# A change to a kernel

A Trainium2 kernel in raw Bass. Each change is traced through the code before it is run; then its result is given, and at the end why.

## The inputs

From the reference program:

~~~python
D_MODEL = 1024
BATCH = 1
SEQ = 1024
DEPTH = 1
ROPE_THETA = 10000.0
NORM_EPS = 1e-6
Q_BLOCK = 128
DIFF_HEADS = 4
DIFF_HEAD_DIM = 64
DIFF_V_DIM = 2 * DIFF_HEAD_DIM
DIFF_WIDTH = DIFF_HEADS * DIFF_V_DIM
DIFF_QK_COLS = DIFF_HEADS * 2 * DIFF_HEAD_DIM
MLA_HEADS = 4
MLA_NOPE = 128
MLA_ROPE = 64
MLA_V = 128
MLA_Q_RANK = 384
MLA_KV_RANK = 256
MLA_WIDTH = MLA_HEADS * MLA_V
SPLIT_SIZES = (DIFF_QK_COLS, DIFF_QK_COLS, DIFF_WIDTH, DIFF_WIDTH,
               MLA_Q_RANK, MLA_KV_RANK, MLA_ROPE, MLA_WIDTH,
               D_MODEL, D_MODEL)
IN_COLS = sum(SPLIT_SIZES)
HEAD_DIM = 64
D_ATTN = D_MODEL // 2
D_RWKV = D_MODEL - D_ATTN
D_MIX = D_ATTN + D_RWKV
N_ATTN_HEADS = D_ATTN // HEAD_DIM
N_RWKV_HEADS = D_RWKV // HEAD_DIM
DILATED_BRANCHES = ((128, 1), (512, 4), (2048, 16))
LORA_DECAY = 32
LORA_AAA = 32
LORA_MV = 32
LORA_GATE = 96
D_FF = 4 * D_MODEL
GN_EPS = 64e-5
N_SHIFT = 3 * D_RWKV + LORA_DECAY + LORA_AAA + LORA_GATE
def setup_inputs(seed=0):
    out = dict(first_inputs(seed))
    for name, value in second_inputs(seed + 1).items():
        if name != "x":
            out[name + "_2"] = value
    return out
def setup_inputs(seed=0):
    import zlib
    import numpy as np
    out = dict(_drawn_inputs(seed))
    spreads = {}
    factors = {'diff_lambda_q1': 5.049,
     'diff_lambda_k1': 3.657,
     'diff_lambda_q2': 8.0,
     'mla_q_norm': 8.0,
     'mla_kv_norm': 8.0,
     'decay_up_2': 5.228,
     'aaa_a0_2': 3.783,
     'gn_w_2': 3.47,
     'gn_b_2': 8.0}
    for name, (base, spread) in spreads.items():
        noise = np.random.default_rng([zlib.crc32(name.encode()), seed]).standard_normal(out[name].shape)
        drawn = base * np.exp(spread * noise) if base else spread * noise
        out[name] = __import__('jax').numpy.asarray(drawn.astype(out[name].dtype))
    for name, factor in factors.items():
        out[name] = (out[name] * factor).astype(out[name].dtype)
    return out
~~~

## The kernel

This version passes the check below. Parts that the changes do not touch are left out, as marked.

~~~python
import concourse.bass as bass
from concourse import mybir
from concourse.alu_op_type import AluOpType as ALU
from contextlib import ExitStack
import math
import numpy as np
F32 = mybir.dt.float32
F32R = mybir.dt.float32r
I32 = mybir.dt.int32
ACT = mybir.ActivationFunctionType
AX = mybir.AxisListType
S = 1024
# ... lines 13 to 25 left out
        assert not self.dry or key not in self.value, key
# ... lines 27 to 29 left out
        key = key if isinstance(key, tuple) else (key,)
# ... lines 31 to 34 left out
    def then_inc(self, handle, by):
        return self
# ... lines 37 to 39 left out
    def wait_ge(self, handle, value):
        if self.e is not None and self.seen.get(handle.name, 0) < value:
            self.seen[handle.name] = value
            self.e.wait_ge(handle, value)
    def tt(self, out, a, b, op):
        return self.e.tensor_tensor(out, a, b, op) if self.e else self.none
    def ts(self, out, a, s1, op0, s2=None, op1=None):
        if not self.e:
            return self.none
        return self.e.tensor_scalar(out, a, s1, None, op0) if op1 is None else self.e.tensor_scalar(out, a, s1, s2, op0, op1)
    def stt(self, out, a, s, b, op0, op1):
        return self.e.scalar_tensor_tensor(out, a, s, b, op0, op1) if self.e else self.none
# ... lines 52 to 55 left out
    def scan(self, out, a, b, first, op0, op1):
        return self.e.tensor_tensor_scan(out, a, b, first, op0, op1) if self.e else self.none
    def copy(self, out, a):
        return self.e.tensor_copy(out, a) if self.e else self.none
    def recip(self, out, a):
        return self.e.reciprocal(out, a) if self.e else self.none
    def red(self, out, a, op):
        return self.e.tensor_reduce(out, a, AX.X, op) if self.e else self.none
    def memset(self, out, v):
        return self.e.memset(out, v) if self.e else self.none
    def act(self, out, a, f, bias=0.0, scale=1.0, acc=None):
        if not self.e:
            return self.none
        if acc is None:
            return self.e.activation(out, a, f, bias=bias, scale=scale)
        return self.e.activation(out, a, f, bias=bias, scale=scale, accum_out=acc)
    def mm(self, out, l, r, start, stop):
        return self.e.matmul(out, l, r, start=start, stop=stop) if self.e else self.none
# ... lines 74 to 79 left out
        self.lanes, self.at, self.mark, self.last = lanes, 0, {}, [None] * len(lanes)
    def restart(self):
        self.at, self.last = 0, [None] * len(self.lanes)
    def go(self, e, key, out, a, lane=None):
        key = key if isinstance(key, tuple) else (key,)
        if lane is None:
            lane = self.at
            self.at = (self.at + 1) % len(self.lanes)
        s = self.lanes[lane]
        if self.last[lane] is not None:
            e.wait_ge(*s[self.last[lane]])
        self.last[lane] = key
        self.mark[key] = (s, key)
        e.dma(out, a).then_inc(*s(*key))
    def __getitem__(self, key):
        key = key if isinstance(key, tuple) else (key,)
        if key not in self.mark:
            return self.lanes[0]["none"]
        s, key = self.mark[key]
# ... lines 99 to 101 left out
class Banks:
    def __init__(self, ids):
        self.ids, self.i = ids, -1
    def next(self):
        self.i = (self.i + 1) % len(self.ids)
        return self.ids[self.i]
class Ring:
    def __init__(self, bufs):
        self.bufs, self.i = bufs, -1
    def next(self):
        self.i = (self.i + 1) % len(self.bufs)
        return self.i, self.bufs[self.i]
def constants():
# ... lines 115 to 121 left out
    dist = (q[:, None] + 896) - np.arange(1024)[None, :]
    cnt = ((dist >= 0) & (dist <= 128)).astype(int)
# ... lines 124 to 130 stand in the diff
        m = 1 << l
# ... lines 132 to 138 stand in the diff
    c["hsel"] = hs
# ... lines 140 to 142 left out
    inv = (10000.0 ** (-np.arange(0, 64, 2, dtype=np.float64) / 64)).astype(f)
# ... lines 144 to 151 left out
class Weights:
    def __init__(self, raws, wr, w_raw, w_hi, w_lo):
        self.raws, self.wr, self.w_raw, self.w_hi, self.w_lo = raws, wr, w_raw, w_hi, w_lo
        self.plan, self.at, self.upto, self.info, self.done_by = [], {}, {}, {}, {}
    def add(self, src, K, n, slots=6, raws=3):
        self.plan.append((src, K, n, slots, raws))
    def block(self, w, c0, n, k0=0, K=8, **kw):
        self.add(w[k0 * 128:(k0 + K) * 128, c0:c0 + n].rearrange("(k p) n -> p k n", p=128), K, n, **kw)
# ... lines 160 to 166 left out
        self.at, self.upto, self.loaded, self.extra, self.extra_raw = {}, {}, 0, {}, {}
    def pump(self, anchor, force=False, times=1):
        for _ in range(times):
# ... lines 170 to 174 left out
        src, K, n, slots, raws = self.plan[self.made]
# ... lines 176 to 194 left out
    def take(self, pe, anchor):
        while self.made <= self.used:
            self.pump(anchor, force=True)
        u = self.used
        self.used += 1
        return (u, *self.parts(u))
# ... lines 201 to 206 left out
        src, K, n, _, _ = self.plan[u]
        o = 2048 * self.info[u][0]
        cut = lambda o: self.wr[:, o:o + K * n].rearrange("p (k n) -> p k n", k=K)
        return cut(o), cut(o + 1024)
    def raw(self, u):
        src, K, n, _, _ = self.plan[u]
# ... lines 213 to 223 left out
    def hi(self, act, anchor):
        for u in self.at.get(anchor, []):
            src, K, n, _, _ = self.plan[u]
# ... lines 227 to 233 left out
            act.act(self.wr[:, o:o + K * n], self.raw(u), ACT.Copy).then_inc(*self.w_hi(u))
    def lo(self, dve, anchor):
        for u in self.at.get(anchor, []):
            src, K, n, _, _ = self.plan[u]
            dve.wait_ge(*self.w_raw[self.info[u][1]][u])
            dve.wait_ge(*self.w_hi[u])
# ... lines 240 to 246 stand in the diff
    while live:
        live = [x for x in live if next(x, "end") != "end"]
def chunks(first, second, chain, norm):
    at = lambda f, t: f(t) if 0 <= t < 8 else iter(())
    for t in range(11):
        together(at(first, t), at(second, t - 1), at(chain, t - 2), at(norm, t - 3))
def program(nc, a, out):
    ctx = ExitStack()
    with ctx, nc.allow_non_contiguous_dma(reason="small vectors onto partitions"):
        def place(name, n, parts=True):
            two = None
            if parts:
                with nc.sbuf_tensor(name + "r", [128, n], F32R) as two:
                    pass
            return ctx.enter_context(nc.sbuf_tensor(name, [128, n], F32)), two
        C, _ = place("C", 3848, False)
        RAWS, _ = place("RAWS", 3072, False)
        WF, WR = place("W", 12288)
        AF, AR = place("A", 16384)
        R, RR = place("R", 16504)
        PS = ctx.enter_context(nc.psum_tensor("PS", [128, 4096], F32))
        Bk = [PS[:, 512 * b:512 * b + 512] for b in range(8)]
        junk = PS[:, 3072:4096]
        signals = []
        def signal(name, by=1):
            signals.append(Signal(ctx.enter_context(nc.semaphore(name)), by))
            return signals[-1]
        load = Loads([signal(f"load{i}", 16) for i in range(6)])
        store = Loads([signal(f"store{i}", 16) for i in range(8)])
        w_raw = [signal(f"w_raw{i}", 16) for i in range(3)]
        w_hi, w_lo, w_used = signal("w_hi"), signal("w_lo"), signal("w_used")
        mm_done, tr_done, sc_done, pv_done = signal("mm_done"), signal("tr_done"), signal("sc_done"), signal("pv_done")
        ms_sum, ms_mean, ms_root, ms_inv = signal("ms_sum"), signal("ms_mean"), signal("ms_root"), signal("ms_inv")
        scaled, t_hi, t_lo = signal("scaled"), signal("t_hi"), signal("t_lo")
        out_act, out_dve, tr_act, tr_dve = signal("out_act"), signal("out_dve"), signal("tr_act"), signal("tr_dve")
# ... lines 282 to 284 left out
        p_copied, p_moved, att_out = signal("p_copied"), signal("p_moved"), signal("att_out")
        od_square, od_sum, od_scale, od_root, od_out = (signal(n) for n in ("od_square", "od_sum", "od_scale", "od_root", "od_out"))
# ... lines 287 to 294 stand in the diff
        m_hi, m_lo, added, added_last, relu_out, squared, u_hi, u_lo = (
            signal(n) for n in ("m_hi", "m_lo", "added", "added_last", "relu_out", "squared", "u_hi", "u_lo"))
        top = [0]
        def take(n):
            top[0] += n
            return C[:, top[0] - n:top[0]]
# ... lines 301 to 307 stand in the diff
        hsel = take(2)
        invf = take(32)
        trig = take(512)
# ... lines 311 to 313 left out
        g_att = take(4)
# ... lines 315 to 320 stand in the diff
        AH = AR[:, 0:8192].rearrange("p (k s) -> p k s", k=8)
        AL = AR[:, 8192:16384].rearrange("p (k s) -> p k s", k=8)
        R0, R1, R2, R3 = (R[:, 4096 * j:4096 * j + 4096] for j in range(4))
# ... lines 324 to 326 left out
        vd = nc.dram_tensor("v_kept", [128, 4096], F32, kind="Internal").ap()
        md = nc.dram_tensor("mix_kept", [128, 4096], F32, kind="Internal").ap()
        xd3 = xd.rearrange("p (t d) -> p t d", t=8)
        vd3 = vd.rearrange("p (t d) -> p t d", t=8)
# ... lines 331 to 335 left out
        def stat(name, n):
            if name not in columns:
                at = columns.get("at", 0)
                at = 0 if at + n > 512 else at
                columns[name], columns["at"] = at, at + n
            return st[:, columns[name]:columns[name] + n]
        W = Weights([RAWS[:, 1024 * j:1024 * j + 1024] for j in range(3)], WR, w_raw, w_hi, w_lo)
# ... lines 343 to 348 left out
        W.slab(w_in, 2048, 384, raws=2)
        W.slab(w_in, 2432, 320, raws=2)
# ... lines 351 to 354 left out
        w1 = a["w_in_first_2"]
        W.slab(w1, 1024)
        for c in range(8):
            W.block(w1, 128 * c, 128)
# ... lines 359 to 367 stand in the diff
        for g in range(17):
# ... lines 369 to 374 left out
        bank = {}
        allb = Banks(list(range(8)))
        free = [[] for _ in range(8)]
        def wait_all(e, marks):
            for m in marks:
                e.wait_ge(*m)
# ... lines 381 to 405 left out
        def pe_half(pe, key, unit, m, s_, last, waits=()):
            u, wh, wl = unit
            b = bank[key] = allb.next()
            wait_all(pe, [w_lo[u]] + free[b] + list(waits))
            tok = slice(512 * s_, 512 * s_ + 512)
            for k in range(8):
                hi, lo = wh[:, k, 0:m], wl[:, k, 0:m]
                pe.mm(Bk[b][0:m, :], hi, AH[:, k, tok], k == 0, False)
                pe.mm(Bk[b][0:m, :], hi, AL[:, k, tok], False, False)
                i = pe.mm(Bk[b][0:m, :], lo, AH[:, k, tok], False, k == 7)
            i.then_inc(*mm_done(*key))
            if last:
                W.done(u, (mm_done, key))
            W.pump(key)
            return b
        def pe_plain(pe, key, n, left, right, K, waits=()):
# ... lines 422 to 428 left out
        def pe_turn(pe, key, src, n, waits, banks, freed):
            for j0 in range(0, n, 4):
                m = min(4, n - j0)
                b = bank[(*key, j0)] = banks.next()
                wait_all(pe, free[b] + waits + [load["ident"]])
                for j in range(m):
                    i = pe.tr(Bk[b][:, 128 * j:128 * j + 128], src[:, (j0 + j) * 128:(j0 + j + 1) * 128], ident)
                i.then_inc(*tr_done(*key, j0))
                free[b] = [freed(j0)]
        def turned(key, j0, n):
            m = min(4, n - j0)
            return Bk[bank.get((*key, j0), 0)][:, 0:128 * m].rearrange("p (j s) -> p j s", j=m)
        def act_turned(act, key, n, dst3, t, lo=0, scale=1.0):
            for j0 in range(0, n, 4):
                act.wait_ge(*tr_done[(*key, j0)])
                m = min(4, n - j0)
                act.act(dst3[:, lo + j0:lo + j0 + m, t * 128:(t + 1) * 128], turned(key, j0, n), ACT.Copy, scale=scale).then_inc(*tr_act(*key, j0))
# ... lines 446 to 451 left out
        def act_parts(act, key, n, t, lo=0, over=()):
# ... lines 453 to 456 left out
        def dve_parts(dve, key, n, t, lo=0, over=()):
# ... lines 458 to 503 left out
        def pe_attention(pe, name, scores, values, waits, outs=(6, 7), beside=None):
# ... lines 505 to 665 left out
        KAP, BET, KHT, RHO = (R[:, 4096 * j:4096 * j + 4096].rearrange("p (c s) -> p c s", c=4) for j in range(4))
        TR = WF[:, 4096:12288]
# ... lines 668 to 670 left out
        T1 = RAWS[:, 2048:3072]
# ... lines 672 to 682 stand in the diff
        half = [x[:, 512 * k:512 * k + 512] for x in spare for k in range(2)]
        L_, Xb, Tt, T_, Xv = ([half[2 * i], half[2 * i + 1]] for i in range(5))
        Ll = [half[10:12], half[12:14]]
        NB, KH, AB, AK = ([half[14 + 2 * i], half[15 + 2 * i]] for i in range(4))
# ... lines 687 to 689 left out
        SH = [T4[:, 256 * j:256 + 256 * j] for j in range(4)]
# ... lines 691 to 699 left out
        FO = R[:, 8192:16384].rearrange("p (t d) -> p t d", t=8)
        ubuf = [RR[:, 2048 * j:2048 * j + 2048] for j in range(4)]
        relu_buf = [trig, grow[:, 0:512]]
        WC3 = WC.rearrange("p (k c) -> p k c", k=4)
        bon3 = bon.rearrange("p (t h) -> p t h", t=8)
        halves = [slice(0, 512), slice(512, 1024)]
# ... lines 706 to 713 left out
        def at(*key):
            return bank.get(key, 0)
        def tensor(pe):
# ... lines 717 to 984 left out
            down(14)
# ... lines 986 to 1004 stand in the diff
                for t in range(8):
                    for p in range(4):
                        m = pe.mm(Bk[b][:, 2 * t:2 * t + 2], mix_sq[p][:, 128 * t:128 * t + 128], hsel, p == 0, p == 3)
                m.then_inc(*mm_done("mix", "ss"))
                free[b] = [ms_mean["mixa", "sum"]]
                yield
                for s_ in range(2):
                    b = bank["mix", "rows", s_] = allb.next()
                    wait_all(pe, free[b] + [ms_inv["mixa"]])
                    for t in range(4):
                        m = pe.tr(Bk[b][:, 128 * t:128 * t + 128], stat("ssa", 8)[:, 4 * s_ + t:4 * s_ + t + 1].to_broadcast([128, 128]), ident)
# ... lines 1016 to 1049 stand in the diff
            def crossed(b, f, start=True, stop=True):
                for j in range(4):
# ... lines 1052 to 1063 left out
            def wait_pair(b, waits=()):
                wait_all(pe, free[b] + free[b + 1] + list(waits))
            def emptied(b, mark):
# ... lines 1067 to 1081 left out
            def turn(t, l):
# ... lines 1083 to 1087 left out
                m.then_inc(*pr_pe("T", t, l))
                emptied(b, pr_act["T", t, l])
# ... lines 1090 to 1096 stand in the diff
                wait_pair(b)
                products(b, t, KHT, KAP).then_inc(*pr_pe("x", t))
# ... lines 1099 to 1449 left out
        def turn_kr(act, t):
            act_turned(act, ("kr", t), 1, kr3, t)
# ... lines 1452 to 1516 stand in the diff
                b = 2 * z
                act.wait_ge(*pr_pe["X", t, l])
                act.act(by_half(Xb[z]), duo(b), ACT.Copy).then_inc(*pr_act("X", t, l))
# ... lines 1520 to 1580 left out
        def vector(dve):
# ... lines 1582 to 1838 left out
            def finish(t):
# ... lines 1840 to 1842 left out
                dve.stt(Y, Y, ss, MASK, ALU.mult, ALU.mult).then_inc(*scaled("ffn", t))
                if t >= 6:
                    wait_all(dve, [scaled["ffn", t], load["x2", t]])
                    dve.tt(X3[t], X3[t], Y, ALU.add).then_inc(*added_last("ffn", t))
# ... lines 1847 to 1850 left out
            up(15)
# ... lines 1852 to 1884 stand in the diff
                dve.red(ssa, Bk[at("mix", "ss")][:, 0:16].rearrange("p (t h) -> p t h", t=8), ALU.add).then_inc(*ms_mean("mixa", "sum"))
                dve.wait_ge(*ms_mean["mixa", "sum"])
                dve.ts(ssa, ssa, 1.0 / 512, ALU.mult, EPS, ALU.add).then_inc(*ms_mean("mixa"))
                dve.wait_ge(*ms_root["mixa"])
                dve.recip(ssa, ssa).then_inc(*ms_inv("mixa"))
                yield
                for s_ in range(2):
                    wait_all(dve, [tr_done["mix", "rows", s_], load["g_att"]])
                    for p in range(4):
                        x = mixA[:, p, halves[s_]]
# ... lines 1895 to 1945 stand in the diff
                dve.tt(by_half(dst), duo(b), mask8(mask), ALU.mult).then_inc(*pr_dve(key, t))
            def less(t, l):
# ... lines 1948 to 1950 left out
                dve.tt(by_head(Tt[z]), now, duo(2 * z), ALU.subtract).then_inc(*pr_dve("N", t, l))
# ... lines 1952 to 1968 left out
            def second(t):
                z = t % 2
                old = [ch_pe["y", t - 2]] if t > 1 else []
# ... lines 1972 to 1984 left out
                yield
                yield
            def chain(t):
                z = t % 2
                for c in range(2):
                    n = 2 * t + c
                    o = slice(64 * c, 64 * c + 64)
                    Sn, Sx = SH[n % 4], SH[(n + 1) % 4]
                    wait_all(dve, [ch_pe["U", n], pr_act["Q", t]] + ([ch_pe["y", t - 2]] if t > 1 else []))
                    dve.tt(by_half(U_[z])[o], duo(4)[o], by_half(QS[z])[o], ALU.add).then_inc(*ch_dve("U", n))
                    yield
                    yield
                    wait_all(dve, [ch_pe["D", n], ch_dve["S", n]] + ([ch_pe["y", t - 2]] if t > 1 else []))
                    dve.tt(Sx, Bk[4][:, 0:256], Sn, ALU.add).then_inc(*ch_dve("D", n))
                    dve.wait_ge(*ch_dve["D", n])
# ... lines 2000 to 2120 left out
        def add_up(po, key, groups, bufs, t):
# ... lines 2122 to 2129 left out
            i.then_inc(*rot_half(*key))
            po.wait_ge(*rot_half[key])
# ... lines 2132 to 2189 stand in the diff
                wait_all(po, waits)
                po.tt(Ll[z][l % 2].rearrange("p (h s) -> p h s", h=8), L_[z].rearrange("p (h s) -> p h s", h=8),
                      lvl[l].unsqueeze(1).to_broadcast([128, 8, 64]), ALU.mult).then_inc(*pr_pool("lv", t, l))
# ... lines 2193 to 2228 left out
        def sync(sp):
# ... lines 2230 to 2290 left out
            for key, dst, name, c0, n in (
# ... lines 2292 to 2294 left out
                    ("k_k", kk_c, "k_k_2", 0, 512), ("k_a", ka_c, "k_a_2", 0, 512)):
# ... lines 2296 to 2302 stand in the diff
            get("dil", MASK, a["c_dil"])
# ... lines 2304 to 2318 stand in the diff
            get("mixa", MAf, md)
# ... lines 2320 to 2324 left out
            wait_all(sp, [m_lo[j, i] for j in range(4) for i in range(2)] + [store["x1", t] for t in range(8)])
# ... lines 2326 to 2358 left out
~~~

## The check

Each version is built for the chip and then run in the instruction-level simulator with its race detector on. The run must end, and the outputs must be finite and agree with the reference within bounds. A version can fail by a data race, a semaphore race, a deadlock, NaN or inf, wrong values, a read of memory that it has not written, or a refusal by the build. The simulator fills memory that was never written with NaN and refuses most reads of bytes that still belong to an earlier tile.

## Change 1, to the kernel above

~~~diff
--- before.py
+++ after.py
@@ -124,7 +124,6 @@
     cnt += (dist >= 0) & (dist % 4 == 0) & (dist <= 512)
     cnt += (dist >= 0) & (dist % 16 == 0)
     c["dil"] = np.where(cnt > 0, -np.log(np.maximum(cnt, 1)), FAR).astype(f)
-    same = (q[:, None] // 64) == (q[None, :] // 64)
     t, s_ = (q % 64)[:, None], np.arange(64)[None, :]
     masks = []
     for l in range(6):
@@ -132,7 +131,6 @@
         masks.append((t // (2 * m) == s_ // (2 * m)) & ((t // m) % 2 == 1) & ((s_ // m) % 2 == 0))
     masks += [t > s_, s_ > t, s_ >= t]
     c["masks"] = np.concatenate([x.astype(f) for x in masks] + [-masks[-1].astype(f), (t == s_).astype(f)], 1)
-    c["bones"] = same.astype(f)
     hs = np.zeros((128, 2), f)
     hs[:64, 0] = 1
     hs[64:, 1] = 1
@@ -240,7 +238,7 @@
             o = 2048 * self.info[u][0]
             hi, lo = self.wr[:, o:o + K * n], self.wr[:, o + 1024:o + 1024 + K * n]
             dve.tt(lo, self.raw(u), hi.bitcast(F32), ALU.subtract).then_inc(*self.w_lo(u))
-STREAMS = (((0, 0), (1, 0)), ((0, 1), (1, 1)), ((0, 2), (1, 2), (2, 0)), ((0, 3), (1, 3), (2, 1)), ((2, 2), (2, 3)))
+STREAMS = (((0, 0), (1, 0)), ((0, 1), (1, 1)), ((0, 2), (1, 2)), ((0, 3), (1, 3)), ((2, 0), (2, 1)), ((2, 2), (2, 3), "g"))
 N_EARLY = 2
 def together(*programs):
     live = list(programs)
@@ -287,8 +285,8 @@
         lr_mean, lr_root, lr_inv, lr_scaled, lr_pool = (signal(n) for n in ("lr_mean", "lr_root", "lr_inv", "lr_scaled", "lr_pool"))
         gated, sigmoid, weighted, merged = signal("gated"), signal("sigmoid"), signal("weighted"), signal("merged")
         zero_dve = signal("zero_dve")
-        z_out, z_diff, z_mixed, lw_done, xg_done = (signal(n) for n in ("z_out", "z_diff", "z_mixed", "lw_done", "xg_done"))
-        el_dve, el_act, el_pool = signal("el_dve"), signal("el_act"), signal("el_pool")
+        z_out, z_mixed, lw_done, xg_done = (signal(n) for n in ("z_out", "z_mixed", "lw_done", "xg_done"))
+        el_dve, el_act = signal("el_dve"), signal("el_act")
         pr_pe, pr_act, pr_dve, pr_pool = signal("pr_pe"), signal("pr_act"), signal("pr_dve"), signal("pr_pool")
         ch_pe, ch_dve, ch_out = signal("ch_pe"), signal("ch_dve"), signal("ch_out")
         gn_dve, gn_act, gn_pool, gn_last = signal("gn_dve"), signal("gn_act"), signal("gn_pool"), signal("gn_last")
@@ -301,7 +299,6 @@
         ident = take(128)
         MASK = take(1024)
         grow = take(1024)
-        bones = take(128)
         cut64 = lambda k: grow[:, 64 * k:64 * k + 64]
         lvl = [cut64(l) for l in range(6)]
         slow, supt, incl, minus_incl, ident64 = (cut64(k) for k in range(6, 11))
@@ -315,6 +312,7 @@
         posi, posf = take(8), take(8)
         lamv = take(8)
         mu_c, w0_c, a0_c, kk_c, ka_c, rk_c = take(14), take(4), take(4), take(4), take(4), take(4)
+        mu_less, ka_less = take(14), take(4)
         WC = take(64)
         bon = take(64)
         assert top[0] <= 3848
@@ -359,9 +357,11 @@
         two = dict(slots=2, raws=2)
         W.block(w1, 3072, 128, **two)
         for group in STREAMS:
-            for j, p in group:
-                W.block(w1, 1536 + 512 * j + 128 * p, 128, **two)
-        W.block(w1, 3136, 96, **two)
+            for x in group:
+                if x == "g":
+                    W.block(w1, 3136, 96, **two)
+                else:
+                    W.block(w1, 1536 + 512 * x[0] + 128 * x[1], 128, **two)
         for c in range(2):
             for j in range(4):
                 W.block(a["w_out_2"][0], 512 * c, 512, k0=2 * j, K=2, **(two if c == 0 and j < N_EARLY else {}))
@@ -672,11 +672,13 @@
         T2, T3, T4 = (TR[:, 1024 * j:1024 * j + 1024] for j in range(3))
         inv_rows = [T1[:, 0:128], T1[:, 128:256]]
         mix_sq = [T2, T3, T4, T1]
+        SIGW, SIGA, SQ, TS = T2, T3, T4, T4
         LW = TR[:, 3072:4096]
         XG = LW
         Zf = [TR[:, 4096:5128], TR[:, 5128:6160]]
-        TS = TR[:, 6160:7184]
-        UPS, UPW = TR[:, 7184:7696], trig
+        E4 = TR[:, 6160:7184]
+        UPS, UP = TR[:, 7184:7696], trig
+        v_ring = [UPS, trig]
         GW, GB = MASK[:, 0:512], MASK[:, 512:1024]
         VT = AF[:, 0:4096].rearrange("p (t d) -> p t d", t=8)
         spare = [AF[:, 4096 + 1024 * j:5120 + 1024 * j] for j in range(12)]
@@ -986,19 +988,23 @@
             allb.ids, allb.i = list(range(6)), -1
             down(15)
         def pe_streams(pe):
+            turn_v = []
             def stream(key, m):
                 u = W.take(pe, key)
-                free[pe_half(pe, (*key, 0), u, m, 0, False)] = [z_out[(*key, 0)]]
-                yield
-                free[pe_half(pe, (*key, 1), u, m, 1, True)] = [z_out[(*key, 1)]]
-                yield
+                for s_ in range(2):
+                    free[pe_half(pe, (*key, s_), u, m, s_, s_ == 1)] = [z_mixed[(*key, s_)]]
+                    if turn_v:
+                        c = turn_v.pop()
+                        pe_turn(pe, ("zv", c), TS, 8, [z_mixed["z", 2, c, 1]], allb, lambda j0: tr_act["zv", c, j0])
+                    yield
             def streams(p):
-                for j, c in STREAMS[p]:
-                    yield from stream(("z", j, c), 128)
-                    if j == 2:
-                        pe_turn(pe, ("zv", c), TS, 8, [z_mixed["z", 2, c]], allb, lambda j0: tr_act["zv", c, j0])
-                if p == 4:
-                    yield from stream(("z", "g"), 96)
+                for x in STREAMS[p]:
+                    if x == "g":
+                        yield from stream(("z", "g"), 96)
+                        continue
+                    yield from stream(("z", *x), 128)
+                    if x[0] == 2:
+                        turn_v.append(x[1])
             def mix_rows():
                 b = bank["mix", "ss"] = allb.next()
                 wait_all(pe, free[b] + [ms_sum["mixa", p] for p in range(4)] + [load["hsel"]])
@@ -1016,34 +1022,43 @@
                     m.then_inc(*tr_done("mix", "rows", s_))
                     free[b] = [tr_dve["mixa", 3, s_]]
                 yield
+            def by_token(key, src, waits, emptied):
+                b = bank[key] = allb.next()
+                wait_all(pe, free[b] + waits + [load["hsel"]])
+                for t in range(8):
+                    m = pe.mm(Bk[b][:, 2 * t:2 * t + 2], src[:, 128 * t:128 * t + 128], hsel, True, True)
+                m.then_inc(*mm_done(*key))
+                free[b] = [emptied]
             def elements(p):
-                for what, up in (("w", UPW), ("a", UPS)):
-                    for s_ in range(2):
+                for s_ in range(2):
+                    for j, what in enumerate("wa"):
                         b = bank["el", what, p, s_] = allb.next()
-                        wait_all(pe, free[b] + [load["decay_up"], load["aaa_up"], lw_done["lw"]] + [zero_dve[i] for i in range(3)])
-                        pe.mm(Bk[b], up[:, 128 * p:128 * p + 128], LW[:, halves[s_]], True, True).then_inc(*mm_done("el", what, p, s_))
+                        wait_all(pe, free[b] + [load["decay_up"], load["aaa_up"], lw_done["lw"]])
+                    for j, what in enumerate("wa"):
+                        r = slice(32 * j, 32 * j + 32)
+                        b = bank["el", what, p, s_]
+                        pe.mm(Bk[b], UP[r, 128 * p:128 * p + 128], LW[r, halves[s_]], True, True).then_inc(*mm_done("el", what, p, s_))
                         free[b] = [el_act[what, p, s_]]
-                yield
+                by_token(("el", "s", p), SQ, [el_act["sq", p]], el_dve["max", p])
+                yield
+                yield
+                inv = stat(("kn", p), 16)
                 for s_ in range(2):
                     b = bank["el", "n", p, s_] = allb.next()
-                    wait_all(pe, free[b] + [el_pool["sq", p], load["bones"]])
-                    pe.mm(Bk[b], bones, BET[:, p, halves[s_]], True, True).then_inc(*mm_done("el", "n", p, s_))
-                    free[b] = [el_act["n", p, s_]]
-                yield
-                yield
-                yield
-                yield
-                b = bank["el", "b", p] = allb.next()
-                wait_all(pe, free[b] + [el_dve["b0", p], load["hsel"]])
-                for t in range(8):
-                    m = pe.mm(Bk[b][:, 2 * t:2 * t + 2], BET[:, p, 128 * t:128 * t + 128], hsel, True, True)
-                m.then_inc(*mm_done("el", "b", p))
-                free[b] = [el_dve["bon", p]]
+                    wait_all(pe, free[b] + [el_dve["inv", p]])
+                    for t in range(4):
+                        for h in range(2):
+                            c = 8 * s_ + 2 * t + h
+                            m = pe.mm(Bk[b][64 * h:64 * h + 64, 128 * t:128 * t + 128], inv[:, c:c + 1].to_broadcast([128, 64]), ident, True, True)
+                    m.then_inc(*mm_done("el", "n", p, s_))
+                    free[b] = [el_dve["kap0", p, s_]]
+                yield
+                by_token(("el", "b", p), SIGW, [el_dve["b0", p]], el_dve["bon", p])
                 yield
             for _ in stream(("z", "w"), 128):
                 pass
-            for p in range(5):
-                together(streams(p), elements(p - 1) if p else mix_rows())
+            for p in range(6):
+                together(streams(p), mix_rows() if p == 0 else elements(p - 1) if p < 5 else iter(()))
         def pe_chunks(pe):
             cross = ((0, 0), (1, 1), (0, 1), (1, 0))
             lo = lambda k: slice(64 * k, 64 * k + 64)
@@ -1090,7 +1105,7 @@
             def first(t):
                 z = t % 2
                 b = 2 * z
-                wait_pair(b, [el_pool["bet", 3], el_dve["kht", 3], el_dve["rho", 3]])
+                wait_pair(b, [el_dve["rho", 3], el_dve["kht", 3], el_dve["kap", 3], el_dve["bet", 3]])
                 products(b, t, KAP, BET).then_inc(*pr_pe("l", t))
                 emptied(b, pr_dve["l", t])
                 yield
@@ -1452,65 +1467,68 @@
         def u_free(g, j):
             return mm_done["down", g, 7, 1]
         def act_streams(act):
-            zfree = {}
             count = [0]
-            def stream(key, cols, m):
+            old = {}
+            def stream(key, cols, mu):
                 W.hi(act, key)
                 n = count[0]
                 count[0] += 1
                 zf = Zf[n % 2]
                 for s_ in range(2):
-                    wait_all(act, [mm_done[(*key, s_)]] + zfree.get(n - 2, []))
-                    act.act(zf[0:cols, 8 + 512 * s_:520 + 512 * s_], Bk[at(*key, s_)][0:cols, :], ACT.Copy).then_inc(*z_out(*key, s_))
                     W.hi(act, (*key, s_))
+                    wait_all(act, [mm_done[(*key, s_)], load["mu"], load["mu_w"], load["mu_g"], zero_dve["pad", n % 2]] + old.get(n - 2, []))
+                    act.act(zf[0:cols, 8 + 512 * s_:520 + 512 * s_], Bk[at(*key, s_)][0:cols, :], ACT.Copy, scale=mu).then_inc(*z_out(*key, s_))
+                    if turn_v:
+                        turned_v(turn_v.pop())
                     yield
-                zfree[n] = [z_mixed[key]]
+                old[n] = [z_mixed[(*key, 1)]]
+            turn_v = []
+            def turned_v(c):
+                for h in range(2):
+                    wait_all(act, [tr_done["zv", c, 4 * h]] + ([store["v", c - 1, h]] if c else [mm_done["el", "a", 3, 1]]))
+                    act.act(v_ring[h].rearrange("p (t d) -> p t d", t=4), turned(("zv", c), 4 * h, 8), ACT.Copy).then_inc(*tr_act("zv", c, 4 * h))
             def streams(p):
-                for j, c in STREAMS[p]:
-                    yield from stream(("z", j, c), 128, 128)
-                    if j == 2:
-                        n = count[0] - 1
-                        act_turned(act, ("zv", c), 8, Zf[n % 2][:, 0:1024].rearrange("p (t d) -> p t d", t=8), 0)
-                        zfree[n] = [zero_dve["v", c]]
-                if p == 4:
-                    yield from stream(("z", "g"), 96, 96)
+                for x in STREAMS[p]:
+                    if x == "g":
+                        yield from stream(("z", "g"), 96, mu_c[0:96, 13:14])
+                        continue
+                    yield from stream(("z", *x), 128, mu_c[:, 4 * x[0] + x[1]:4 * x[0] + x[1] + 1])
+                    if x[0] == 2:
+                        turn_v.append(x[1])
             def mix_rows():
                 ssa = stat("ssa", 8)
                 act.wait_ge(*ms_mean["mixa"])
                 act.act(ssa, ssa, ACT.Sqrt).then_inc(*ms_root("mixa"))
                 yield
             def elements(p):
-                wait_elements(act, p)
-                for what, dst, col in (("w", T3, w0_c), ("a", T2, a0_c)):
+                act.wait_ge(*z_mixed["z", 1, p, 1])
+                act.act(SQ, KHT[:, p, :], ACT.Square, scale=kk_c[:, p:p + 1]).then_inc(*el_act("sq", p))
+                yield
+                inv = stat(("kn", p), 16)
+                act.wait_ge(*el_dve["max", p])
+                act.act(inv, inv, ACT.Sqrt).then_inc(*el_act("root", p))
+                if p:
+                    wait_all(act, [mm_done["el", "b", p - 1], el_dve["b1", p - 1]])
+                for what, dst, col in (("w", SIGW, w0_c), ("a", SIGA, a0_c)):
                     for s_ in range(2):
                         act.wait_ge(*mm_done["el", what, p, s_])
                         act.act(dst[:, halves[s_]], Bk[at("el", what, p, s_)], ACT.Sigmoid, bias=col[:, p:p + 1]).then_inc(*el_act(what, p, s_))
-                yield
-                for s_ in range(2):
-                    act.wait_ge(*mm_done["el", "n", p, s_])
-                    act.act(T4[:, halves[s_]], Bk[at("el", "n", p, s_)], ACT.Sqrt).then_inc(*el_act("n", p, s_))
-                yield
-                yield
-                act.wait_ge(*el_dve["less", p])
-                act.act(T3, T3, ACT.Exp).then_inc(*el_act("e3", p))
-                yield
-                wait_all(act, [el_dve["kht1", p], el_dve["sum", p]])
-                act.act(T4, T1, ACT.Exp).then_inc(*el_act("e4", p))
-                yield
-                act.wait_ge(*el_pool["b1", p])
-                act.act(T2, T1, ACT.Exp, scale=-1.0).then_inc(*el_act("e2", p))
-                yield
-            for _ in stream(("z", "w"), 64, 128):
+                wait_all(act, [el_act["a", p, 1], store["mix"]])
+                act.act(BET[:, p, :], SIGA, ACT.Identity, bias=ka_less[:, p:p + 1], scale=ka_c[:, p:p + 1]).then_inc(*el_act("ka", p))
+                yield
+                wait_all(act, [el_dve["sum", p]] + ([el_dve["kap", p - 1]] if p else []))
+                act.act(E4, T1, ACT.Exp, scale=-math.exp(-0.5)).then_inc(*el_act("e4", p))
+                act.wait_ge(*el_act["e4", p])
+                act.act(T1, T1, ACT.Exp, scale=math.exp(-0.5)).then_inc(*el_act("e2", p))
+                yield
+            for _ in stream(("z", "w"), 64, mu_c[0:64, 12:13]):
                 pass
-            act.wait_ge(*z_mixed["z", "w"])
+            wait_all(act, [z_mixed["z", "w", 0], z_mixed["z", "w", 1]])
             act.act(LW[0:32, :], LW[0:32, :], ACT.Tanh).then_inc(*lw_done("lw"))
-            for p in range(5):
-                together(streams(p), elements(p - 1) if p else mix_rows())
-            wait_all(act, [z_mixed["z", "g"], mm_done["el", "a", 3, 1]])
+            for p in range(6):
+                together(mix_rows() if p == 0 else elements(p - 1) if p < 5 else iter(()), streams(p))
+            wait_all(act, [z_mixed["z", "g", 1], mm_done["el", "a", 3, 1]])
             act.act(XG[0:96, :], TS[0:96, :], ACT.Sigmoid).then_inc(*xg_done("xg"))
-        def wait_elements(e, p):
-            if p:
-                wait_all(e, [el_pool["bet", p - 1], el_pool["kap", p - 1], el_act["e3", p - 1], el_dve["kht", p - 1]])
         def act_chunks(act):
             def inverse(t, l):
                 z = t % 2
@@ -1852,33 +1870,36 @@
             down(14)
             down(15, finish)
         def dve_streams(dve):
-            dve.memset(UPS, 0.0).then_inc(*zero_dve(0))
-            dve.memset(UPW, 0.0).then_inc(*zero_dve(1))
-            dve.memset(LW[64:128, :], 0.0).then_inc(*zero_dve(2))
-            dve.memset(Zf[0][:, 0:8], 0.0).then_inc(*zero_dve(3))
-            dve.memset(Zf[1][:, 0:8], 0.0).then_inc(*zero_dve(4))
-            def stream(key, cols, muc, dst):
+            for j in range(2):
+                dve.memset(Zf[j][:, 0:8], 0.0).then_inc(*zero_dve("pad", j))
+            wait_all(dve, [load["mu"], load["mu_w"], load["mu_g"], load["k_a"]])
+            dve.ts(mu_less[:, 0:12], mu_c[:, 0:12], -1.0, ALU.mult, 1.0, ALU.add)
+            dve.ts(mu_less[0:64, 12:13], mu_c[0:64, 12:13], -1.0, ALU.mult, 1.0, ALU.add)
+            dve.ts(mu_less[0:96, 13:14], mu_c[0:96, 13:14], -1.0, ALU.mult, 1.0, ALU.add)
+            dve.ts(ka_less, ka_c, -1.0, ALU.mult, 1.0, ALU.add).then_inc(*zero_dve("less"))
+            dve.wait_ge(*zero_dve["less"])
+            count = [0]
+            def stream(key, cols, less, dst, waits=()):
                 W.lo(dve, key)
                 n = count[0]
                 count[0] += 1
-                W.lo(dve, (*key, 0))
-                yield
-                W.lo(dve, (*key, 1))
-                wait_all(dve, [z_diff[key], load["mu"], load["mu_w"], load["mu_g"]])
-                dve.stt(dst, TS[0:cols, :], muc, Zf[n % 2][0:cols, 8:1032], ALU.mult, ALU.add).then_inc(*z_mixed(*key))
-                yield
-            count = [0]
+                for s_ in range(2):
+                    W.lo(dve, (*key, s_))
+                    wait_all(dve, [z_out[(*key, s_)]] + list(waits))
+                    dve.stt(dst[:, halves[s_]], Bk[at(*key, s_)][0:cols, :], less, Zf[n % 2][0:cols, 7 + 512 * s_:519 + 512 * s_],
+                            ALU.mult, ALU.add).then_inc(*z_mixed(*key, s_))
+                    yield
             def streams(p):
-                for j, c in STREAMS[p]:
-                    muc = mu_c[:, 4 * j + c:4 * j + c + 1]
+                for x in STREAMS[p]:
+                    if x == "g":
+                        yield from stream(("z", "g"), 96, mu_less[0:96, 13:14], TS[0:96, :], [tr_done["zv", 3, 4]])
+                        continue
+                    j, c = x
+                    less = mu_less[:, 4 * j + c:4 * j + c + 1]
                     if j < 2:
-                        yield from stream(("z", j, c), 128, muc, (RHO, KHT)[j][:, c, :])
-                        continue
-                    yield from stream(("z", j, c), 128, muc, TS)
-                    dve.wait_ge(*store["v", c])
-                    dve.memset(Zf[(count[0] - 1) % 2][:, 0:8], 0.0).then_inc(*zero_dve("v", c))
-                if p == 4:
-                    yield from stream(("z", "g"), 96, mu_c[0:96, 13:14], TS[0:96, :])
+                        yield from stream(("z", *x), 128, less, (RHO, KHT)[j][:, c, :])
+                    else:
+                        yield from stream(("z", *x), 128, less, TS, [tr_done["zv", c - 1, 4]] if c else [mm_done["el", "s", 3]])
             def mix_rows():
                 ssa = stat("ssa", 8)
                 dve.wait_ge(*mm_done["mix", "ss"])
@@ -1895,51 +1916,45 @@
                         dve.stt(x, x, g_att[:, p:p + 1], Bk[at("mix", "rows", s_)], ALU.mult, ALU.mult).then_inc(*tr_dve("mixa", p, s_))
                 yield
             def elements(p):
-                wait_elements(dve, p)
                 r_, k_, b_, h_ = RHO[:, p, :], KAP[:, p, :], BET[:, p, :], KHT[:, p, :]
-                wait_all(dve, [z_mixed["z", 0, p], z_mixed["z", 1, p]] + [load[n] for n in ("k_k", "k_a", "r_k", "w0", "a0")])
-                dve.ts(k_, h_, kk_c[:, p:p + 1], ALU.mult).then_inc(*el_dve("kk", p))
-                yield
-                dve.wait_ge(*el_act["w", p, 1])
-                dve.ts(T3, T3, -math.exp(-0.5), ALU.mult).then_inc(*el_dve("lw", p))
-                wait_all(dve, [el_dve["lw", p], load["reset"]])
-                dve.scan(T1, MASK, T3, 0.0, ALU.mult, ALU.add).then_inc(*el_dve("sum", p))
-                dve.wait_ge(*el_dve["sum", p])
-                dve.tt(T3, T1, T3, ALU.subtract).then_inc(*el_dve("less", p))
-                yield
-                dve.wait_ge(*el_act["n", p, 1])
-                dve.ts(T4, T4, 1e-12, ALU.max).then_inc(*el_dve("max", p))
-                dve.wait_ge(*el_dve["max", p])
-                dve.recip(T4[:, 0:512], T4[:, 0:512]).then_inc(*el_dve("inv0", p))
-                yield
-                dve.recip(T4[:, 512:1024], T4[:, 512:1024]).then_inc(*el_dve("inv1", p))
-                wait_all(dve, [el_dve["inv1", p], el_pool["sq", p]])
-                dve.tt(k_, k_, T4, ALU.mult).then_inc(*el_dve("kap0", p))
-                wait_all(dve, [el_dve["kap0", p], el_act["a", p, 1]])
-                dve.ts(T4, T2, -1.0, ALU.add).then_inc(*el_dve("a-1", p))
-                yield
-                dve.wait_ge(*el_dve["a-1", p])
-                dve.ts(T4, T4, ka_c[:, p:p + 1], ALU.mult, 1.0, ALU.add).then_inc(*el_dve("ka", p))
-                dve.wait_ge(*el_dve["ka", p])
-                dve.tt(h_, h_, T4, ALU.mult).then_inc(*el_dve("kht1", p))
-                wait_all(dve, [el_dve["kht1", p], mm_done["el", "n", p, 1]])
-                dve.stt(b_, r_, rk_c[:, p:p + 1], h_, ALU.mult, ALU.mult).then_inc(*el_dve("b0", p))
-                yield
+                inv = stat(("kn", p), 16)
+                wait_all(dve, [mm_done["el", "s", p]] + [load[n] for n in ("k_k", "r_k", "w0", "a0")])
+                dve.ts(inv, Bk[at("el", "s", p)][:, 0:16], 1e-24, ALU.max).then_inc(*el_dve("max", p))
+                yield
+                dve.wait_ge(*el_act["root", p])
+                dve.recip(inv, inv).then_inc(*el_dve("inv", p))
+                wait_all(dve, [el_act["w", p, 1], load["reset"]] + ([el_act["e2", p - 1], el_dve["bet", p - 1]] if p else []))
+                dve.scan(T1, MASK, SIGW, 0.0, ALU.mult, ALU.add).then_inc(*el_dve("sum", p))
+                dve.wait_ge(*el_act["ka", p])
+                dve.tt(b_, h_, b_, ALU.mult).then_inc(*el_dve("kht1", p))
+                wait_all(dve, [el_dve["kht1", p], el_dve["sum", p]])
+                dve.stt(SIGW, r_, rk_c[:, p:p + 1], b_, ALU.mult, ALU.mult).then_inc(*el_dve("b0", p))
+                yield
+                for s_ in range(2):
+                    dve.wait_ge(*mm_done["el", "n", p, s_])
+                    dve.stt(k_[:, halves[s_]], h_[:, halves[s_]], kk_c[:, p:p + 1], Bk[at("el", "n", p, s_)], ALU.mult, ALU.mult).then_inc(
+                        *el_dve("kap0", p, s_))
                 wait_all(dve, [el_act["e4", p], el_dve["b0", p]])
-                dve.tt(r_, r_, T4, ALU.mult).then_inc(*el_dve("rho", p))
-                dve.copy(WC.rearrange("p (k c) -> p k c", k=4)[:, p, :], T4.rearrange("p (c n) -> p n c", n=64)[:, 63, :]).then_inc(*el_dve("wc", p))
-                yield
+                dve.tt(r_, r_, E4, ALU.mult).then_inc(*el_dve("rho", p))
+                dve.copy(WC3[:, p, :], E4.rearrange("p (c n) -> p n c", n=64)[:, 63, :]).then_inc(*el_dve("wc", p))
+                yield
+                wait_all(dve, [el_act["e2", p], el_dve["kap0", p, 1]])
+                dve.tt(h_, b_, T1, ALU.mult).then_inc(*el_dve("kht", p))
+                dve.wait_ge(*el_dve["kht", p])
+                dve.tt(b_, k_, SIGA, ALU.mult).then_inc(*el_dve("b1", p))
+                dve.wait_ge(*el_dve["b1", p])
+                chunk = lambda x: x.rearrange("p (c n) -> p c n", n=64)
+                dve.tt(chunk(k_)[:, :, 1:64], chunk(k_)[:, :, 1:64], chunk(E4)[:, :, 0:63], ALU.mult).then_inc(*el_dve("kap", p))
+                dve.tt(b_, b_, T1, ALU.mult).then_inc(*el_dve("bet", p))
                 dve.wait_ge(*mm_done["el", "b", p])
                 dve.copy(bon3[:, :, 2 * p:2 * p + 2], Bk[at("el", "b", p)][:, 0:16].rearrange("p (t h) -> p t h", t=8)).then_inc(*el_dve("bon", p))
-                wait_all(dve, [el_act["e2", p], el_dve["b0", p]])
-                dve.tt(h_, h_, T2, ALU.mult).then_inc(*el_dve("kht", p))
-            wait_all(dve, [load["mu_w"]])
-            for _ in stream(("z", "w"), 64, mu_c[0:64, 12:13], LW[0:64, :]):
+                yield
+            for _ in stream(("z", "w"), 64, mu_less[0:64, 12:13], LW[0:64, :]):
                 pass
-            for p in range(5):
-                together(streams(p), elements(p - 1) if p else mix_rows())
+            for p in range(6):
+                together(streams(p), mix_rows() if p == 0 else elements(p - 1) if p < 5 else iter(()))
         def dve_chunks(dve):
-            wait_all(dve, [el_pool["bet", 3], el_dve["wc", 3]])
+            wait_all(dve, [el_dve["bet", 3], el_dve["wc", 3]])
             dve.memset(SH[0], 0.0).then_inc(*ch_dve("S", 0))
             def masked(key, t, dst, b, mask, waits):
                 wait_all(dve, [pr_pe[key, t]] + waits)
@@ -2132,58 +2147,12 @@
             buf = bufs[0][t % 2]
             po.copy(buf[:, 64:128], buf[:, 0:64]).then_inc(*rot_sum(*key))
         def po_streams(po):
-            count = [0]
-            tsfree = [None]
-            def stream(key, cols):
-                n = count[0]
-                count[0] += 1
-                yield
-                zf = Zf[n % 2]
-                wait_all(po, [z_out[(*key, 0)], z_out[(*key, 1)], zero_dve[4]] + ([tsfree[0]] if tsfree[0] else []))
-                if n >= 2 and zpad[0].get(n - 2):
-                    po.wait_ge(*zpad[0][n - 2])
-                po.tt(TS[0:cols, :], zf[0:cols, 7:1031], zf[0:cols, 8:1032], ALU.subtract).then_inc(*z_diff(*key))
-                tsfree[0] = z_mixed[key]
-                yield
-            zpad = [{}]
-            def streams(p):
-                for j, c in STREAMS[p]:
-                    yield from stream(("z", j, c), 128)
-                    if j == 2:
-                        n = count[0] - 1
-                        wait_all(po, [tr_act["zv", c, 0], tr_act["zv", c, 4]])
-                        store.go(po, ("v", c), vd3[:, :, 128 * c:128 * c + 128], Zf[n % 2][:, 0:1024].rearrange("p (t d) -> p t d", t=8))
-                        zpad[0][n] = zero_dve["v", c]
-                        tsfree[0] = tr_done["zv", c, 4]
-                if p == 4:
-                    yield from stream(("z", "g"), 96)
-            def elements(p):
-                wait_elements(po, p)
-                k_, b_ = KAP[:, p, :], BET[:, p, :]
-                po.wait_ge(*store["mix"])
-                po.wait_ge(*el_dve["kk", p])
-                po.tt(b_, k_, k_, ALU.mult).then_inc(*el_pool("sq", p))
-                yield
-                yield
-                yield
-                yield
-                yield
-                wait_all(po, [el_dve["kap0", p], el_act["a", p, 1], mm_done["el", "b", p]])
-                po.tt(b_, k_, T2, ALU.mult).then_inc(*el_pool("b1", p))
-                wait_all(po, [el_act["e3", p]])
-                po.tt(k_, k_, T3, ALU.mult).then_inc(*el_pool("kap", p))
-                yield
-                wait_all(po, [el_act["e2", p], el_pool["b1", p]])
-                po.tt(b_, b_, T2, ALU.mult).then_inc(*el_pool("bet", p))
-            for _ in stream(("z", "w"), 64):
-                pass
-            def mix_rows():
-                yield
-                yield
-                po.wait_ge(*tr_dve["mixa", 3, 1])
-                store.go(po, "mix", md, R1)
-            for p in range(5):
-                together(streams(p), elements(p - 1) if p else mix_rows())
+            po.wait_ge(*tr_dve["mixa", 3, 1])
+            store.go(po, "mix", md, R1)
+            for c in range(4):
+                for h in range(2):
+                    po.wait_ge(*tr_act["zv", c, 4 * h])
+                    store.go(po, ("v", c, h), vd3[:, 4 * h:4 * h + 4, 128 * c:128 * c + 128], v_ring[h].rearrange("p (t d) -> p t d", t=4))
         def po_chunks(po):
             def level(t, l, waits):
                 z = t % 2
@@ -2296,7 +2265,6 @@
                 get(key, dst, vec_cols(name, c0, n))
             get("r_k", rk_c, a["r_k_2"].rearrange("l (k h) c -> (h c) (l k)", h=2))
             get("masks", grow[:, 0:704], a["c_masks"])
-            get("bones", bones, a["c_bones"])
             get("hsel", hsel, a["c_hsel"])
             W.load_until(sp, ("v2", 7))
             wait_all(sp, [scaled["final", 7]])
@@ -2304,15 +2272,15 @@
             W.load_until(sp, ("dil", 31))
             wait_all(sp, [row_max["dil", 31, 1]])
             get("reset", MASK, a["c_reset"])
-            wait_all(sp, [zero_dve[0], zero_dve[1]])
-            get("decay_up", UPW[0:32, :], a["decay_up_2"][0])
-            get("aaa_up", UPS[32:64, :], a["aaa_up_2"][0])
+            get("decay_up", UP[0:32, :], a["decay_up_2"][0])
+            get("aaa_up", UP[32:64, :], a["aaa_up_2"][0])
             W.load_until(sp, ("z", "g", 1))
             wait_all(sp, [el_dve["sum", 3], mm_done["el", "a", 3, 1]])
             get("gn_w", GW, row("gn_w_2"))
             get("gn_b", GB, row("gn_b_2"))
+            wait_all(sp, [store["v", c, h] for c in range(4) for h in range(2)])
             get("gate_up", UPS[0:96, :], a["gate_up_2"][0])
-            wait_all(sp, [mm_done["z", "g", 1]] + [store["v", c] for c in range(4)])
+            wait_all(sp, [mm_done["z", "g", 1]])
             for j in range(4):
                 get(("vt", j), VT[:, 2 * j:2 * j + 2, :], vd3[:, 2 * j:2 * j + 2, :])
             wait_all(sp, [pr_pe["ak", 7], store["mix"]])
~~~

### Trace

1. Hunks in order.
- `constants`: `same` and `c["bones"]` go.
- `STREAMS`: six groups, with "g" inside the last.
- Signals: `z_diff` and `el_pool` go.
- C tensor: `bones` (128 columns) goes; `mu_less` (14) and `ka_less` (4) come. The area shrinks.
- Weight plan: "g" follows (2,3).
- Aliases: `SIGW, SIGA, SQ, TS = T2, T3, T4, T4`; `E4` takes the old TS columns TR 6160:7184; `UP = trig`; `v_ring = [UPS, trig]`.
- PE: streams freed by `z_mixed`, delayed turns of v, new `by_token`, K=32 products, inverse norms broadcast through `ident`.
- PE chunks: `first` waits on four `el_dve` marks.
- ACT: scaled evacuation, `turned_v`, new `elements`.
- DVE: `mu_less`, half-width mixing from PSUM, new `elements`; `dve_chunks` waits `el_dve["bet", 3]`.
- Pool: only stores remain.
- Sync: zero waits go, up-matrices load into `UP`, `gate_up` waits for the v stores.

2. Token shift. ACT writes mu*z to `zf[0:cols, 8 + 512 * s_:520 + 512 * s_]`. DVE reads `7 + 512 * s_:519 + 512 * s_`. For s_=0 that is the zero pad at column 7 plus tokens 0..510; for s_=1 columns 519:1031, tokens 511..1022. With `less` = 1-mu the sum is z(1-mu)+mu*previous. DVE waits `z_out[(*key, s_)]`, so the two reads of the bank are ordered, and PE reuses the bank after `z_mixed`. Zf reuse at n-2 waits `z_mixed[(*key, 1)]`. Closed.

3. Small matmuls. `UP[r]` and `LW[r]` both start at partition 0 or 32, so the row tiles match, and w and a go to different banks. The inverse-norm product gives out[m,n] = inv[n]; column 8*s_+2*t+h is token block 4s_+t, head h. The outputs at partitions 0 and 64 are disjoint quadrants with no accumulation across them. Rows 64:128 of LW are no longer read, so dropping the memsets is harmless.

4. Algebra. `max(sum, 1e-24)`, root and reciprocal match a clamp of 1e-12 after the root. Identity with scale ka and bias 1-ka gives 1+(a-1)ka. The scan sums sigmoids, E4 = exp(-c*sum) and T1 = exp(+c*sum). KAP at n≥1 takes E4 at n-1 and n=0 takes factor 1, the exclusive sum within a 64-token chunk. Values hold.

5. Is a deadlock possible in a middle round, p=1? PE: half 0, w/a, "s"; half 1; half 2, n; half 3, b. ACT: SQ, out 0; `max` wait, root, sigmoids, BET, out 1; `sum` wait, E4, e2, out 2; out 3. DVE: mix 0, max; mix 1, inv, scan, b0; mix 2, kap0, rho; mix 3, the rest, bon. Each wait points to an earlier step or an earlier op of the same step. If the ring has eight banks, half 2 of the next round waits `el_dve["bon", p]`, which belongs to the previous round. No cycle found.

6. Round p=4. DVE's (2,0) half 0 waits `mm_done["el", "s", 3]`. PE issues that after its half 0 and needs only `el_act["sq", 3]`, which is first in ACT's round. `turned_v(0)` waits `mm_done["el", "a", 3, 1]`, so `trig` has no reader left. TS for (2,1) waits `tr_done["zv", 0, 4]`. Last round: (2,3) is turned inside "g", and DVE's "g" waits `tr_done["zv", 3, 4]`. The ring buffers wait for `store["v", c - 1, h]`. Closed.

7. Does ACT's SQ read `kk_c` before its load is known to have landed? ACT waits only `z_mixed["z", 1, p, 1]`, and the early DVE wait list has `k_a` but not `k_k`. On the printed sync order k_k, k_a, r_k, masks, hsel, dil, reset, the seventh load returns to k_k's lane of six, and `Loads.go` waits for it. Stream weights issued after `reset` carry that order to ACT through `w_raw`. The `get` helper and some lines there are left out, so this stays a weak possibility, not a finding.

8. In-element reuse. SIGW is overwritten by b0 after `el_dve["sum", p]`; the next sigmoid waits `mm_done["el", "b", p - 1]` and `el_dve["b1", p - 1]`. T1's next scan waits `e2` and `bet`. SQ's next write follows `max`, which follows PE's read. BET waits `store["mix"]`, which covers R1. Closed.

9. TS moved onto T4, so who else uses T4 after the streams? The unchanged line is `SH = [T4[:, 256*j:256 + 256*j] for j in range(4)]`: the chunk states occupy TR 2048:3072, exactly the new TS. Before the change TS was TR 6160:7184, disjoint from SH.

10. The last user of TS is stream "g". DVE writes `TS[0:96, :]` for both halves and increments `z_mixed("z", "g", 1)`. ACT then waits that mark and runs `act.act(XG[0:96, :], TS[0:96, :], ACT.Sigmoid).then_inc(*xg_done("xg"))`, reading all 1024 columns.

11. What does DVE do after `z_mixed("z", "g", 1)`? `dve_streams` ends, since elements for p=5 is `iter(())`. `dve_chunks` opens with `wait_all(dve, [el_dve["bet", 3], el_dve["wc", 3]])`, both DVE's own marks from round 4. Next is `dve.memset(SH[0], 0.0)`, writing T4 columns 0:256 on 128 partitions. Nothing there waits `xg_done`.

12. Could another edge order them? ACT's read starts only after `z_mixed` of g half 1, which is DVE's instruction just before the memset. DVE's last wait on ACT was `z_out` of g half 1, earlier in ACT's stream than the Sigmoid. Loads in `gn_w` and `gate_up` concern MASK and UPS. The overview page of the Trainium skill says engines run in parallel and are ordered only by semaphores. So the memset and the Sigmoid's read of partitions 0:96, columns 0:256 are unordered; the gate could also read zeros there. The same memset also follows the g half 0 write of those bytes with no DVE semaphore wait of its own on it.

13. Other moved buffers: E4 (TR 6160:7184) is clear of Zf, which ends at 6160, and of UPS, which starts at 7184. XG over LW waits for the last a product. `gate_up` into UPS waits for all v stores. No further fault.

14. Weighing: the missing order between ACT's sigmoid of TS and DVE's clear of SH[0] exists on every schedule and comes right at the end of the streams. The `kk_c` question is weaker. The race detector should report the T4 overlap before values are compared; wrong gate values would be the consequence. Forecast: a data race.

Verdict before the run: it fails with a data race (chance of passing: 5 in 100).

### Result

The version deadlocked.

~~~text
DeadlockException: Deadlock detected!
simulate(): machine quiescent with 26 timeline(s) still parked — deadlock:
  core 0 I-10524: parked on SemWait { wait: SyncWait { sync_type: semaphore, id: 127, ant_name: Some("ms_inv"), wait_mode: sem_ge_imm, wait_value: Some(25), wait_reg: None }, receive_overhead_ns: 29 }
  core 0 I-20991: parked on SemWait { wait: SyncWait { sync_type: semaphore, id: 165, ant_name: Some("z_out"), wait_mode: sem_ge_imm, wait_value: Some(3), wait_reg: None }, receive_overhead_ns: 7 }
[cut]
~~~

## Trying a fix

The two printed waits fit DVE and PE in round 0; the other 24 are cut. `z_out` 3 is `("z", 0, 0, 0)`, since stream `("z", "w")` supplies counts 1 and 2. `ms_inv` 25 is likely PE's wait for `ms_inv["mixa"]`. The change's ACT line `together(mix_rows() if p == 0 ...` puts `mix_rows` first, so ACT waits `ms_mean["mixa"]` before evacuating that half. DVE runs `streams(0)` first and waits for that evacuation before writing `ms_mean["mixa"]`: a cycle. Step 5 examined only p=1. The repair can put ACT's first evacuation before its wait; a leading `yield` does so and keeps elements first in later rounds. Also mended: step 12's unordered clear of SH[0], and step 7's unproved load of `kk_c`.

~~~diff
--- before.py
+++ after.py
@@ -1498,9 +1498,10 @@
             def mix_rows():
                 ssa = stat("ssa", 8)
+                yield
                 act.wait_ge(*ms_mean["mixa"])
                 act.act(ssa, ssa, ACT.Sqrt).then_inc(*ms_root("mixa"))
                 yield
             def elements(p):
-                act.wait_ge(*z_mixed["z", 1, p, 1])
+                wait_all(act, [z_mixed["z", 1, p, 1], load["k_k"]])
                 act.act(SQ, KHT[:, p, :], ACT.Square, scale=kk_c[:, p:p + 1]).then_inc(*el_act("sq", p))
                 yield
@@ -1955,5 +1956,5 @@
                 together(streams(p), mix_rows() if p == 0 else elements(p - 1) if p < 5 else iter(()))
         def dve_chunks(dve):
-            wait_all(dve, [el_dve["bet", 3], el_dve["wc", 3]])
+            wait_all(dve, [el_dve["bet", 3], el_dve["wc", 3], xg_done["xg"]])
             dve.memset(SH[0], 0.0).then_inc(*ch_dve("S", 0))
             def masked(key, t, dst, b, mask, waits):
~~~

ACT now evacuates half 0, DVE mixes it and writes the mean, ACT takes the root before half 1, and DVE's reciprocal frees PE. Rounds 1 to 5 keep their order. The `xg_done` wait needs only DVE's finished mixing and an earlier PE product, so it adds no cycle. No buffer grows. The remaining risk is a hazard in left-out chunk buffers or weight handling, which the early deadlock would have hidden. Chance of passing: 77 in 100.

The patched version passed the check.

The pass confirms that no deadlock is left with ACT's leading `yield`. The waits on `xg_done["xg"]` and `load["k_k"]` went in with it, so the run does not show that either was needed; the load may already have been ordered, as step 7 allowed. The patch cures the fault and keeps the change. All of DVE's chunk work now waits for ACT's gate sigmoid, although of the printed lines only the writes into `SH` are known to need it. The patched version was not run on a chip.

## Why change 1 failed

What decides the case is that each engine's program is in order. Two engines deadlock when each one's wait stands before the increment that the other needs, and `together` fixes that order by its arguments. Before the change ACT's line was `together(streams(p), elements(p - 1) if p else mix_rows())`, the same order as DVE's, so the evacuation came ahead of the wait for the mean. The change also put a wait for `z_out` into DVE's first step; before it, Pool waited for both halves, and DVE waited for `z_diff` one step later. ACT's wait for `ms_mean["mixa"]` is not one of the two printed waits; it follows from the printed code. A chip would hang too, since the debugging page of the Trainium skill lists an unsatisfiable set of semaphore waits as a cause of hangs (not run).

The trace in hindsight. Step 5 went wrong by asking about a deadlock only in "a middle round, p=1", and step 6 went on to p=4 and the last round. Round p=0, where the partner is `mix_rows()` instead of `elements`, was never walked. In p=1 ACT's first element piece waits for `z_mixed["z", 1, p - 1, 1]` of an earlier group, written with the round's p, so elements first is harmless there. Writing ACT's and DVE's first wait of round 0 side by side would have shown the cycle.

The race of steps 9 to 12 follows from the printed code if `dve_chunks` starts straight after `dve_streams` (the calls are not printed), but the run stopped long before it, so the race was never reported. In the patched version the memset of `SH[0]` stands behind `xg_done["xg"]`, which removes it. Step 14 ranked it first because round 0 was unchecked.

To carry over. When a change reorders the arguments of an interleaving helper or moves a wait between engines, write out each engine's waits and increments in program order for every distinct partner program, including the first round, and look for a cycle.
